# A change to a kernel

A Trainium2 kernel in raw Bass. Each change is traced through the code before it is run; then its result is given, and at the end why.

## The inputs

From the reference program:

~~~python
D_MODEL = 1024
BATCH = 1
SEQ = 1024
DEPTH = 2
DEC_BATCH = 8
DEC_SEQ = 8
PAST_LEN = 4096
PAGE_SIZE = 128
N_A = DEPTH // 2
N_B = DEPTH - N_A
CONV_W = 31
E_A = 2 * D_MODEL
HEAD_DIM = 64
N_HEADS = D_MODEL // HEAD_DIM
E_B = N_HEADS * HEAD_DIM
PLE_DIM = 256
Q_BLOCK = 128
F_BIAS_INIT = 3.0
EPS = 1e-6
kernel_name = 'yoco_conformer_fox_decode_step'
_drawn_inputs = setup_inputs
def setup_inputs(seed: int = 0) -> dict:
    key = jax.random.key(seed)
    ks = jax.random.split(key, 32)
    n_pages = PAST_LEN // PAGE_SIZE
    n_used = DEC_BATCH * n_pages
    n_pool = n_used + max(1, n_used // 4)
    f32 = jnp.float32
    def nrm(k, shape, scale):
        return jax.random.normal(k, shape, f32) * scale
    perm = jax.random.permutation(ks[0], n_pool)
    page_table = perm[:n_used].reshape(DEC_BATCH, n_pages).astype(jnp.int32)
    return {
        'x_prompt': nrm(ks[1], (BATCH, SEQ, D_MODEL), 1.0),
        'x_sample': nrm(ks[2], (DEC_BATCH, DEC_SEQ, D_MODEL), 1.0),
        'state_conv': nrm(ks[3], (N_A, DEC_BATCH, CONV_W - 1, E_A), 1.0),
        'cache_k': nrm(ks[4], (n_pool, PAGE_SIZE, N_HEADS, HEAD_DIM), 1.0),
        'cache_v': nrm(ks[5], (n_pool, PAGE_SIZE, N_HEADS, HEAD_DIM), 1.0),
        'cache_logf': jax.nn.log_sigmoid(F_BIAS_INIT + nrm(ks[6], (n_pool, PAGE_SIZE, N_HEADS), 1.0)),
        'page_table': page_table,
        'p_prompt': nrm(ks[7], (DEPTH, BATCH, SEQ, PLE_DIM), 1.0),
        'p_sample': nrm(ks[8], (DEPTH, DEC_BATCH, DEC_SEQ, PLE_DIM), 1.0),
        'a_norm': 1.0 + nrm(ks[9], (N_A, D_MODEL), 0.02),
        'a_w_in': nrm(ks[10], (N_A, D_MODEL, 3 * E_A), D_MODEL ** -0.5),
        'a_conv_w': nrm(ks[11], (N_A, CONV_W, E_A), CONV_W ** -0.5),
        'a_conv_b': nrm(ks[12], (N_A, E_A), 0.02),
        'a_ln_g': 1.0 + nrm(ks[13], (N_A, E_A), 0.02),
        'a_ln_b': nrm(ks[14], (N_A, E_A), 0.02),
        'a_w_out': nrm(ks[15], (N_A, E_A, D_MODEL), E_A ** -0.5),
        'kv_norm': 1.0 + nrm(ks[16], (D_MODEL,), 0.02),
        'kv_w': nrm(ks[17], (D_MODEL, 2 * E_B + N_HEADS), D_MODEL ** -0.5),
        'kv_k_norm': 1.0 + nrm(ks[18], (HEAD_DIM,), 0.02),
        'kv_f_bias': F_BIAS_INIT + nrm(ks[19], (N_HEADS,), 0.1),
        'b_norm': 1.0 + nrm(ks[20], (N_B, D_MODEL), 0.02),
        'b_w_q': nrm(ks[21], (N_B, D_MODEL, 2 * E_B), D_MODEL ** -0.5),
        'b_q_norm': 1.0 + nrm(ks[22], (N_B, HEAD_DIM), 0.02),
        'b_w_out': nrm(ks[23], (N_B, E_B, D_MODEL), E_B ** -0.5),
        'ple_w': nrm(ks[24], (DEPTH, PLE_DIM, D_MODEL), PLE_DIM ** -0.5),
        'ple_gate_w': nrm(ks[25], (DEPTH, D_MODEL, D_MODEL), D_MODEL ** -0.5),
    }
def setup_inputs(seed=0):
    import zlib
    import numpy as np
    out = dict(_drawn_inputs(seed))
    spreads = {}
    factors = {'cache_logf': 3.185,
     'a_conv_b': 4.768,
     'a_ln_g': 7.443,
     'a_ln_b': 8.0,
     'kv_norm': 2.84,
     'kv_k_norm': 2.833,
     'b_norm': 8.0,
     'b_q_norm': 8.0}
    for name, (base, spread) in spreads.items():
        noise = np.random.default_rng([zlib.crc32(name.encode()), seed]).standard_normal(out[name].shape)
        drawn = base * np.exp(spread * noise) if base else spread * noise
        out[name] = __import__('jax').numpy.asarray(drawn.astype(out[name].dtype))
    for name, factor in factors.items():
        out[name] = (out[name] * factor).astype(out[name].dtype)
    return out
~~~

## The kernel

This version passes the check below. Parts that the changes do not touch are left out, as marked.

~~~python
from contextlib import ExitStack
import concourse.bass as bass
from concourse import mybir
F32 = mybir.dt.float32
F32R = mybir.dt.float32r
BF16 = mybir.dt.bfloat16
I32 = mybir.dt.int32
ALU = mybir.AluOpType
ACT = mybir.ActivationFunctionType
AX_X = mybir.AxisListType.X
ds = bass.ds
P = 128
D = 1024
KD = D // P
SEQ = 1024
DB, DS = 8, 8
RS = DB * DS
R = SEQ + RS
RCH = [(0, 384), (384, 768), (768, R)]
# ... lines 20 to 23 left out
H, HD = 16, 64
PAIRS = H // 2
PLE = 256
EPS = 1e-6
PAST, PAGE = 4096, 128
NPG = PAST // PAGE
GP = 4
NG = NPG // GP
NQ = SEQ // P
USAMP = HIST + SEQ
SW = HIST + DS
UEXT = USAMP + DB * SW
# ... lines 36 to 42 stand in the diff
B_ID, B_MD, B_SD, B_SP, B_MN, B_BF, B_M4, B_N = 0, 128, 256, 384, 640, 1152, 1152, 1408
TILE = 4352
def atleast(eng, sem, value):
    if not isinstance(value, int) or value > 0:
        eng.wait_ge(sem, value)
def flat(ap):
    return ap.rearrange("p a n -> p (a n)")
def build(nc, xT, pT, wA, wO, wP, wB, wW, cw, est, cst, fcon, bcon, ck, cv, clf, ptab,
          yT, cpT, csT, kT, vR, lfT):
    zT = nc.dram_tensor("zT_scr", (NCH, P, R), F32, kind="Internal").ap()
    qT = nc.dram_tensor("qT_scr", (PAIRS, P, R), F32, kind="Internal").ap()
# ... lines 54 to 60 left out
    with ExitStack() as ctx:
        sbuf_base = (nc.sbuf_base + 31) // 32 * 32
        sbuf_end = nc.sbuf_usable_end
        class Map:
            def __init__(self, at):
                self.at = at
            def __call__(self, name, shape, dt=F32):
                n = 2 if dt == BF16 else 4
                for s in shape[1:]:
                    n *= s
                t = nc.alloc_sbuf_tensor_at(name, shape, dt, offset=self.at)
                self.at += (n + 31) // 32 * 32
                assert self.at <= sbuf_end, (name, self.at, sbuf_end)
                return t
# ... lines 75 to 80 stand in the diff
        FCON = m("FCON", [P, 3, P])
        IDENT, ONES, BONES = FCON[:, 0, :], FCON[:, 1, :], FCON[:, 2, :]
        PTAB = m("PTAB", [1, DB * NPG], I32)
# ... lines 84 to 88 left out
        CSUM = m("CSUM", [P, R])
        AS = m("AS", [P, R])
        CWT = [m(f"CWT{s}", [P, CW + 1]) for s in range(2)]
        at_h = m.at
        HH = m("HH", [P, KD, R], F32R)
        HL = m("HL", [P, KD, R], F32R)
        at_c = m.at
# ... lines 96 to 99 left out
        WL = [m(f"WL{s}", [P, SLOT], F32R) for s in range(2)]
# ... lines 101 to 129 left out
        GH = m("GH", [P, KD, R], F32R)
        GL = m("GL", [P, KD, R], F32R)
        m = Map(at_c + TILE)
        KC = [m(f"KC{s}", [P, R]) for s in range(2)]
        VR = Map(m.at)("VR", [P, R // P, P])
        SQ3 = m("SQ3", [P, R])
        KN = m("KN", [P, R])
# ... lines 137 to 144 stand in the diff
        PTD = [m(f"PTD{s}", [P, GP, P]) for s in range(2)]
        VNW = m("VNW", [RS, D])
        BCON = m("BCON", [P, B_BF], BF16)
        QDA = m("QDA", [P, DB, PAIRS, 32])
# ... lines 149 to 158 left out
        SMD = m("SMD", [P, NG + 1])
        GMD, NGM, RID = m("GMD", [P, 1]), m("NGM", [P, 1]), m("RID", [P, 1])
        TOT, ZERO = m("TOT", [P, 1]), m("ZERO", [P, 1])
# ... lines 162 to 167 stand in the diff
        QI = [m(f"QI{s}", [P, 2, P], F32R) for s in range(4)]
        QF = [m(f"QF{s}", [P, P]) for s in range(4)]
        KF = Map(at_c + 4 * GP * D)("KF", [P, SEQ])
# ... lines 171 to 175 left out
        KX = [Map(at_r)("KX0", [P, 2, SEQ], F32R), KX1]
        m = Map(at_r + 2 * SLOT * 4)
        KV += [m(f"KV{6 + s}", [P, GP // 2, D]) for s in range(2)]
        VP = [m("VP0", [P, NQ, P]), VP1]
# ... lines 180 to 183 left out
        KNW = m("KNW", [P, PAIRS, RS])
        OE = m("OE", [P, 2 * HD])
# ... lines 186 to 188 left out
        s_rawp = [sem(f"raw_by_pool{s}") for s in range(2)]
# ... lines 190 to 205 left out
        s_gh, s_gl, s_gain = sem("x2_hi"), sem("x2_lo"), sem("weights_gained")
        s_zx, s_fx = sem("z_scaled"), sem("fl_scaled")
        s_kc, s_sq3, s_n, s_rs, s_rc, s_kn, s_kst = (
            sem(x) for x in ("kvq_copy", "sq3", "norm_mm", "norm_sd", "norm_rstd", "normed", "kq_out"))
        s_tr, s_vr, s_vst, s_zc = (sem(x) for x in ("v_transposed", "v_rows", "v_out", "z_silu"))
        s_gst = [sem(f"g_out{s}") for s in range(2)]
        s_fl, s_f, s_fe, s_fst, s_fin = (sem(x) for x in ("fl", "logf_step", "logf_exp", "logf_out", "logf_in"))
        s_lfg, s_lfp, s_cum, s_pb, s_vres = (sem(x) for x in ("past_logf_gathered", "past_logf_in", "past_cum", "past_parts", "past_residual"))
        s_pst = [sem(f"past_out{s}") for s in range(2)]
        s_xs = sem("x2_moved")
# ... lines 216 to 221 left out
        s_pad2, s_bcon, s_qd, s_cb, s_fwd = (
# ... lines 223 to 226 left out
        s_dd, s_qn, s_sc, s_dmx, s_gm, s_ex, s_td, s_dv, s_rd, s_od, s_oe, s_to, s_os = (
# ... lines 228 to 233 stand in the diff
        def paired(eng, n, body):
# ... lines 235 to 241 left out
        def at(t, i):
# ... lines 243 to 245 left out
        def decode_rows(t):
            return t[:, SEQ:R].rearrange("p (b t) -> p b t", t=DS)
# ... lines 248 to 255 left out
        def bank(st, r):
            return PS[:, 3 * st + r, :]
# ... lines 258 to 266 left out
        def unit_bank(st, r):
            return PS[:, UNIT_BANKS[st][r], :]
# ... lines 269 to 292 stand in the diff
            due = T_UNITS + T_LEAD + (x + 1) * (T_END - T_UNITS - T_LEAD) / (N_SLOTS - 2)
            n = min(2 if done % 2 == 0 and done % T_B != 16 and due - done > 1.4 else 1 if due - done > 0.4 else 0,
# ... lines 295 to 319 left out
        def _(sp):
# ... lines 321 to 374 left out
            for m in range(KD):
                u = U_PLE + m
                raw(u, wP[0, m], u % 2, SLOT)
                if m == 2:
# ... lines 379 to 387 stand in the diff
                for kk in range(2):
                    j = NPG * b + GP * (t % NG) + 2 * (h % 2) + kk
                    page = sp.value_load(PTAB[0:1, j:j + 1], min_val=0, max_val=ck.shape[0] - 1)
                    if kk == 0:
                        if h == H_UNITS + 4:
                            sp.wait_ge(s_vst, 32 * PAIRS)
                            for x in range(2):
                                sp.wait_ge(s_gst[x], 16 * PAIRS // 2)
                        elif h == H_UNITS + 6:
                            sp.wait_ge(s_unit, U_W - U_OUT)
                        elif h >= H_UNITS + 8:
                            sp.wait_ge(s_dd, h - 7)
                        elif 4 <= h < H_UNITS + 4:
                            sp.wait_ge(s_dd, h - 3)
                    sp.dma_start(KV[s][:, kk, :], at(ck if t < NG else cv, page)).then_inc(s_kv[s], 16)
            def forget_store():
                sp.wait_ge(s_fl, 1)
                sp.dma_start(fS, FL[0:H, :]).then_inc(s_fst, 16)
# ... lines 406 to 408 left out
            def forget_logs():
                sp.wait_ge(s_f, 15)
                sp.dma_start(lfT.rearrange("h (a n) -> (h a) n", n=FCW), FC_F[:]).then_inc(s_fst, 16)
# ... lines 412 to 442 stand in the diff
                sp.dma_start(RAW[u % 2][:, 0:KD * P].rearrange("p (k n) -> p k n", n=P),
# ... lines 444 to 475 left out
        def colsum(pe, st, src, first=True, last=True, w=None):
            for r, (a, b) in enumerate(RCH):
                mm = pe.matmul(bank(st, r)[:, 0:b - a], ONES if w is None else w, src[:, a:b], start=first, stop=last)
            return mm
        @block.tensor
        def _(pe):
# ... lines 482 to 543 left out
            def main(u, st):
                w = u % 2
                pe.wait_ge(s_lo, u + 1)
                for k in range(KD):
                    if u == U_F:
                        pe.wait_ge(s_gl, k + 1)
                    if u == U_F and k == KD // 2:
                        pe.wait_ge(s_ss2, KD + 1)
                        pe.wait_ge(s_sgp, KD)
                        colsum(pe, 0, SS2).then_inc(s_st2, 1)
                    kk = slice(k * P, (k + 1) * P)
                    for r, (a, b) in enumerate(RCH):
                        out = unit_bank(st, r)[:, 0:b - a]
                        pe.matmul(out, WH[w][:, kk], GH[:, k, a:b], start=k == 0, stop=False)
                        pe.matmul(out, WH[w][:, kk], GL[:, k, a:b], start=False, stop=False)
                        mm = pe.matmul(out, WL[w][:, kk], GH[:, k, a:b], start=False, stop=k == KD - 1)
                    if k == KD - 1:
                        mm.then_inc(s_unit, 1)
                    i = tick_after(u, k)
                    if i is not None:
                        decode_tick(i)
# ... lines 565 to 574 stand in the diff
                    t = pe.transpose(PS[0:n, c // 4, (c % 4) * P:(c % 4 + 1) * P], KC[m % 2][:, c * P:c * P + n], IDENT)
                t.then_inc(s_tr, 1)
            def decode_tick(i):
                b, r = i // T_B, i % T_B
                if b == DB:
                    return
                if r < 16:
                    decode_scores(b, r // 2, r % 2)
                if 18 <= r < 34:
# ... lines 584 to 594 stand in the diff
                if r >= 17 and r % 2 and r < 33:
                    decode_transpose(b, (r - 17) // 2, ev)
            def decode_scores(b, t, x):
                h = 2 * (16 * b + t) + x
                if x == 0:
                    if t == 0:
# ... lines 601 to 609 stand in the diff
                    pe.matmul(PS[:, 4, :], BCON[0:96, B_SD:B_SD + P], CB[:, 512 * t:512 * t + 512], start=True, stop=False)
                for p in (0, 2, 4, 6, 1, 3, 5, 7):
                    j = p // 2
                    mm = pe.matmul(PS[32 * j:32 * j + 32, 4, 256 * x:256 * x + 256], QDA[:, b, p, :],
                                   KV[ring(h)][:, :, P * p:P * p + P], start=False, stop=x == 1 and p % 2 == 1)
                mm.then_inc(s_dd, 1)
            def new_scores(b, ev):
                atleast(pe, s_ev, ev)
# ... lines 618 to 623 stand in the diff
                for x in range(2):
                    for j in range(4):
                        p = 2 * j + x
                        mm = pe.matmul(PS[32 * j:32 * j + 32, 6, 0:RS], QDA[:, b, p, :], KNW[:, p, :],
                                       start=False, stop=x == 1)
                mm.then_inc(s_qn, 1)
            def heads_transpose(b, ev):
                atleast(pe, s_ev, ev)
                pe.wait_ge(s_oe, 2 * b + 2)
                if b < DB - 1:
                    pe.wait_ge(s_sc, 9 * b + 11)
                pe.transpose(PS[:, 6, 0:P], OE[:], IDENT).then_inc(s_to, 1)
            def new_transpose(b, ev):
                atleast(pe, s_ev, ev)
# ... lines 638 to 644 stand in the diff
                pe.wait_ge(s_dv, 9 * b + j + 1)
                atleast(pe, s_ev, ev)
                for kk in range(GP):
                    mm = pe.transpose(PS[:, 6, P * kk:P * kk + P], SC[:, 512 * j + P * kk:512 * j + P * kk + P], IDENT)
                mm.then_inc(s_td, 1)
            def decode_pv(b, j, x):
                h = 2 * (16 * b + NG + j) + x
                if x == 0:
                    pe.wait_ge(s_dv, 9 * b + j + 2)
                pe.wait_ge(s_kv[ring(h)], 32 * fills(h))
                if x == j == 0:
                    pe.wait_ge(s_sc, 9 * b + 9)
                for kk in (2 * x, 2 * x + 1):
# ... lines 658 to 675 stand in the diff
                pe.wait_ge(s_kc, 2 * PAIRS + m)
                main(U_V + m, 1)
# ... lines 678 to 766 left out
        def _(act):
            def hi(u, half_u, s, n=KD * P, conv=False, gained=False):
                if gained:
                    act.wait_ge(s_gain, u - U_F + 1)
                else:
                    act.wait_ge(s_raw[s], 16 * half_u + 16)
                if conv:
                    atleast(act, s_slot, conv_units(u - 2))
                else:
                    act.wait_ge(s_unit, u - 1 - U_OUT)
                act.activation(WH[s][:, 0:n], RAW[s][:, 0:n], ACT.Copy).then_inc(s_hi, 1)
# ... lines 778 to 882 left out
            def hi_next(u0, s, i, n=KD * P, gained=True, less=0):
                hi(u0 + 2 * i + s + 1, i + (u0 + s + 1) // 2 - less, (u0 + s + 1) % 2, n, gained=gained)
# ... lines 885 to 888 left out
            def p_hi(l):
                act.wait_ge(s_prin, 16 * (l + 1))
                for j in range(2):
                    act.activation(PLE_T[l][4][:, j, :], PLE_T[l][3][:, j, :], ACT.Copy).then_inc(s_ph, 1)
            def ple(l, u0):
# ... lines 894 to 900 stand in the diff
                        g = act.activation(PLE_T[l][6][:, a:b], bank(0, r)[:, 0:b - a], ACT.Sigmoid)
# ... lines 902 to 906 left out
            act.wait_ge(s_unit, U_PLE - U_OUT)
# ... lines 908 to 923 left out
            def weights_hi(u):
                if u < U_W:
                    hi(u, u // 2, u % 2, gained=True)
# ... lines 927 to 929 left out
            for r, (a, b) in enumerate(RCH):
                g = act.activation(RSTD2[:, a:b], bank(0, r)[:, 0:b - a], ACT.Sqrt, scale=1.0 / D,
                                   bias=CST[:, C_EPS:C_EPS + 1])
            g.then_inc(s_sd2, 1)
# ... lines 934 to 943 stand in the diff
                act.wait_ge(s_kc, p + 1)
# ... lines 945 to 959 stand in the diff
                act.activation(KC[m % 2][:], KC[m % 2][:], ACT.Silu).then_inc(s_zc, 1)
            def decode_tick(i):
                b, r = i // T_B, i % T_B
                if b == DB:
# ... lines 964 to 970 stand in the diff
                    atleast(act, s_rd, 2 * b - 1)
                    dec_exp(NG)
# ... lines 973 to 979 stand in the diff
                act.wait_ge(s_qn, b + 1)
# ... lines 981 to 989 stand in the diff
            def probs_out(b, j):
# ... lines 991 to 994 left out
                act.activation(PTD[j % 2][:], PS[:, 6, :].rearrange("p (k n) -> p k n", n=P),
                               ACT.Copy).then_inc(s_dv, 1)
                if j < NG - 1:
                    dec_exp(j + 1)
            def dec_exp(c):
                a, e = (512 * c, 512 * c + 512) if c < NG else (PAST, PAST + RS)
                act.activation(SC[:, a:e], SC[:, a:e], ACT.Exp, bias=NGM[:],
                               accum_out=SMD[:, c:c + 1]).then_inc(s_ex, 1)
# ... lines 1003 to 1010 stand in the diff
                    norm(p - 1)
# ... lines 1012 to 1014 left out
            for m in range(2 * PAIRS):
# ... lines 1016 to 1018 left out
                weights_hi(u + 1)
                if m < 2:
# ... lines 1021 to 1030 stand in the diff
                n = P * (order[x % 16 // 2] + 1)
                act.wait_ge(s_nm, x + 1)
                atleast(act, s_trp, evacs(x - 2))
                act.activation(PP[hl][:, 0:n], PS[:, 2 * hl:2 * hl + 2, :].rearrange("p a n -> p (a n)")[:, 0:n],
                               ACT.Exp, bias=NMX[hl][:], accum_out=SMP[hl][:]).then_inc(s_p, 1)
            def prompt_evac(x):
                n = P * (order[x % 16 // 2] + 1)
                atleast(act, s_pv, NQ * (x // 16) + x % 16 // 2)
                for c in range((n + 511) // 512):
                    a, e = 512 * c, min(n, 512 * c + 512)
# ... lines 1041 to 1047 stand in the diff
                early, late = ticks_of[x]
                if early is not None:
# ... lines 1050 to 1062 left out
            for k in range(PAIRS):
# ... lines 1064 to 1071 left out
                act.activation(OH[:, k, :], OPA[:, k, :], ACT.Copy).then_inc(s_oh, 1)
            for m in range(KD):
# ... lines 1074 to 1080 stand in the diff
            act.dma_start(PLE_T[1][3][:], pT[1]).then_inc(s_prin, 16)
            p_hi(1)
            ple(1, U_TAIL)
        @block.gpsimd
        def _(pool):
# ... lines 1086 to 1141 left out
            def gains(u):
# ... lines 1143 to 1152 stand in the diff
            def lo_next(u0, s, i, n=KD * P):
                lo(u0 + 2 * i + s + 1, (u0 + s + 1) % 2, n)
            def add2(m):
                pool.wait_ge(s_sq2, m + 1)
                pool.wait_ge(s_ss2, m + 1)
                pool.tensor_tensor(SS2[:], SS2[:], SQ2[:], ALU.add).then_inc(s_ss2, 1)
# ... lines 1159 to 1179 left out
            gains(U_F + 1)
            add2(KD - 1)
# ... lines 1182 to 1188 stand in the diff
            def store_v(m):
                cols = slice(m * P, m * P + P)
                pool.wait_ge(s_vr, m + 1)
                pool.dma_start(vR[0:SEQ, cols].rearrange("(c p) n -> p c n", p=P), VR[:]).then_inc(s_vst, 16)
                pool.dma_start(vR[SEQ:R, cols], VNW[:, cols]).then_inc(s_vst, 16)
# ... lines 1194 to 1210 left out
            def next_past_bias(b):
                if 0 < b < DB:
                    pool.wait_ge(s_dd, 32 * b - 16)
                    load_past_bias(b)
            def forget_out():
                pool.wait_ge(s_f, F_STEPS)
                pool.dma_start(cPr.rearrange("x h n -> h x n"), FPB[:, :, 0:SEQ]).then_inc(s_fpo, 16)
                pool.dma_start(cNw.rearrange("x h n -> h x n"), FPB[:, :, SEQ:R]).then_inc(s_fpo, 16)
            def new_bias():
                pool.wait_ge(s_fpo, 32)
                for x in range(3):
                    pool.dma_start(CB[32 * x:32 * x + H, PAST:PAST + RS], cNw[x]).then_inc(s_fwd, 16)
# ... lines 1223 to 1231 stand in the diff
            def load_keys(b):
# ... lines 1233 to 1239 stand in the diff
                    constants()
                if p == 3:
                    bias_pad()
                if p == 5:
                    pool.wait_ge(s_pad2, 2)
# ... lines 1245 to 1259 stand in the diff
                if m == 0:
                    store_v(PAIRS - 1)
                else:
                    store_g(m - 1)
# ... lines 1264 to 1273 stand in the diff
                pool.wait_ge(s_q[b % 2], 64 * (b // 2 + 1))
                hi, lo = KX[b % 2][:, 0, :], KX[b % 2][:, 1, :]
                pool.tensor_copy(hi, KF[:]).then_inc(s_ks, 1)
                pool.wait_ge(s_ks, 2 * b + 1)
                pool.tensor_tensor(lo, KF[:], hi.bitcast(F32), ALU.subtract).then_inc(s_ks, 1)
# ... lines 1279 to 1282 left out
            def split_queries(q):
                pool.wait_ge(s_qi[q % 4], 16 * (q // 4 + 1))
                hi, lo = QI[q % 4][:, 0, :], QI[q % 4][:, 1, :]
# ... lines 1286 to 1341 left out
        def _(dve):
# ... lines 1343 to 1456 left out
            dve.reciprocal(RSTD2[:], RSTD2[:]).then_inc(s_inv, 1)
            dve.wait_ge(s_inv, 3)
            def scaled(out, u, st, done, p=P):
                dve.wait_ge(s_unit, u + 1 - U_OUT)
                for r, (a, b) in enumerate(RCH):
# ... lines 1462 to 1474 stand in the diff
                if m == 0:
# ... lines 1476 to 1501 left out
            def forget_logs():
                dve.wait_ge(s_f, 12)
                dve.scalar_tensor_tensor(out=A, in0=A, scalar=1.0, in1=E, op0=ALU.add, op1=ALU.mult).then_inc(s_f, 1)
                dve.wait_ge(s_f, 13)
                dve.tensor_scalar(S, F, 0.0, 1.0, ALU.min, ALU.mult).then_inc(s_f, 1)
                dve.wait_ge(s_f, 14)
                dve.scalar_tensor_tensor(out=F, in0=A, scalar=-2.0, in1=S, op0=ALU.mult, op1=ALU.add).then_inc(s_f, 1)
# ... lines 1509 to 1515 left out
            def forget_parts(xs):
                for x in xs:
                    dve.wait_ge(s_f, 17 + 2 * x)
                    dve.tensor_copy(FPB[:, x, :], C).then_inc(s_f, 1)
                    if x < 2:
                        dve.wait_ge(s_f, 18 + 2 * x)
# ... lines 1522 to 1544 stand in the diff
            def row_max(b):
                dve.wait_ge(s_dmx, 9 * (b + 1))
                dve.tensor_reduce(GMD[:], MXD[:], AX_X, ALU.max).then_inc(s_gm, 1)
                dve.wait_ge(s_gm, 2 * b + 1)
# ... lines 1549 to 1582 stand in the diff
                    forget_minus()
# ... lines 1584 to 1592 left out
                if p == PAIRS + 3:
# ... lines 1594 to 1603 stand in the diff
                    if m == 0:
# ... lines 1605 to 1613 left out
            def prompt_max(x):
                hl = x % 2
# ... lines 1616 to 1690 left out
    rows = np.concatenate([x_prompt[0], x_sample.reshape(RS, D)], 0)
# ... lines 1692 to 1707 left out
    eps = np.full((P, 1), EPS, np.float32)
# ... lines 1709 to 1720 left out
        for hl in range(2):
# ... lines 1722 to 1760 left out
~~~

## The check

Each version is built for the chip and then run in the instruction-level simulator with its race detector on. The run must end, and the outputs must be finite and agree with the reference within bounds. A version can fail by a data race, a semaphore race, a deadlock, NaN or inf, wrong values, a read of memory that it has not written, or a refusal by the build. The simulator fills memory that was never written with NaN and refuses most reads of bytes that still belong to an earlier tile.

## Change 1, to the kernel above

~~~diff
--- before.py
+++ after.py
@@ -36,7 +36,7 @@
 NT = 9
 NV = CW - NT
 SLOT = 10 * P
-U_CONV, U_OUT, U_PLE, U_F, U_K, U_Q, U_V, U_Z, U_W, U_TAIL = 0, 48, 64, 72, 73, 81, 89, 97, 105, 113
+U_CONV, U_OUT, U_PLE, U_F, U_Q, U_K, U_V, U_Z, U_W, U_TAIL = 0, 48, 64, 72, 73, 81, 89, 97, 105, 113
 F_STEPS = 22
 FCW = H * R // P
 C_AN, C_KN, C_BN, C_LG, C_LB, C_K2, C_Q2, C_FB, C_EPS, C_EPQ, C_N = 0, 8, 16, 24, 40, 56, 57, 58, 59, 60, 61
@@ -75,6 +75,7 @@
         def sem(name):
             return ctx.enter_context(nc.semaphore(name))
         PS = ctx.enter_context(nc.psum_tensor("PS", [P, 8, 512], F32))
+        NCHAIN = PS[:, 0:3, :].rearrange("p a n -> p (a n)")[:, 0:R]
         CHAIN = PS[:, 5:8, :].rearrange("p a n -> p (a n)")[:, 0:R]
         m = Map(sbuf_base)
         CST = m("CST", [P, C_N])
@@ -137,8 +138,7 @@
         FC_F, FC_E, FC_S, FC_A = [m(f"FC{x}", [P, FCW]) for x in range(4)]
         m = Map(at_c + 25728)
         SC = Map(m.at)("SC", [P, PAST + P])
-        RS3 = m("RS3", [P, R])
-        FL = m("FL", [P, R])
+        FL = Map(m.at + 4 * (PAST + P - R))("FL", [P, R])
         m = Map(at_c + 25728 + 4 * (PAST + P))
         CB = m("CB", [96, PAST + RS], BF16)
         BRAW, FPB = Map(m.at)("BRAW", [P, B_BF]), Map(m.at)("FPB", [H, 3, R], BF16)
@@ -162,6 +162,9 @@
         PTN = m("PTN", [RS, P])
         OD = m("OD", [P, 4 * HD])
         assert m.at <= at_h
+        m = Map(at_c + 4 * TILE)
+        PTN0, OE0, OT0 = m("PTN0", [RS, P]), m("OE0", [P, 2 * HD]), m("OT0", [P, HD])
+        RID0 = m("RID0", [P, 1])
         M4 = Map(at_c + 5 * GP * D)("M4", [P, B_N - B_M4])
         CP = [Map(at_c + 21632 + 2 * SEQ * s)(f"CP{s}", [96, SEQ], BF16) for s in range(2)]
         m = Map(at_h + KD * R * 4)
@@ -228,6 +231,7 @@
             sem(x) for x in ("pages_used", "new_scores", "sc_copied", "group_max", "dec_max", "dec_exp",
                              "d_transposed", "ptd", "dec_sum", "dec_o", "dec_o_heads",
                              "dec_o_t", "dec_o_done"))
+        s_fn, s_fo = sem("first_new_mm"), sem("first_new_steps")
         s_oz, s_y = sem("oz"), sem("x3")
         s_braw, s_end = sem("masks_in"), sem("y_out")
         block = ctx.enter_context(nc.Block())
@@ -269,24 +273,26 @@
         def wb(u):
             if u == U_F:
                 return 2 * PAIRS
-            if u < U_Q:
-                return u - U_K
-            if u < U_V:
+            if u < U_K:
                 return 2 * PAIRS + 1 + u - U_Q
-            return PAIRS + u - U_V if u < U_Z else 3 * PAIRS + 1 + u - U_Z
+            if u < U_Z:
+                return u - U_K if u < U_V else PAIRS + u - U_V
+            return 3 * PAIRS + 1 + u - U_Z
         def gain_of(u):
-            return C_KN if u < U_Q or U_V <= u < U_Z else C_BN
+            return C_KN if u == U_F or U_K <= u < U_Z else C_BN
         T_B = 36
-        def unit_ticks(u):
-            if u < U_V + 2:
-                return 0, 0
-            return (4 * (u - U_V - 2), 4) if u < U_Z else (24 + 6 * (u - U_Z), 6)
-        SPOTS = {0: (), 4: (1, 3, 5, 7), 6: (1, 2, 3, 5, 6, 7)}
+        UNIT_TICKS = (0, 2, 2, 2, 2, 2, 2, 3) + (0, 1, 6, 6, 7, 7, 7, 7) + (8,) * PAIRS
+        SPOTS = {0: (), 1: (7,), 2: (3, 7), 3: (2, 5, 7), 4: (1, 3, 5, 7), 5: (1, 3, 4, 6, 7), 6: (1, 2, 3, 5, 6, 7),
+                 7: (1, 2, 3, 4, 5, 6, 7), 8: (0, 1, 2, 3, 4, 5, 6, 7)}
         def tick_after(u, k):
-            first, n = unit_ticks(u)
-            return first + SPOTS[n].index(k) if k in SPOTS[n] else None
-        T_UNITS, T_LEAD, T_END = 24 + 6 * PAIRS, 4, T_B * DB + 4
-        H_UNITS = 32 * T_UNITS // T_B
+            if u < U_K:
+                return None
+            spots = SPOTS[UNIT_TICKS[u - U_K]]
+            return sum(UNIT_TICKS[:u - U_K]) + spots.index(k) if k in spots else None
+        NEW_AT = (15,) + (1,) * (DB - 1)
+        I_FIRST = T_B + 32
+        T_UNITS, T_LEAD, T_END = sum(UNIT_TICKS), 4, T_B * DB + 4
+        H_UNITS = sum(i % T_B < 16 or 18 <= i % T_B < 34 for i in range(T_UNITS)) // 4 * 4
         N_SLOTS, N_STEPS = 16 * PAIRS, 16 * DB
         ticks_of, done = [], T_UNITS + T_LEAD
         for x in range(N_SLOTS):
@@ -379,9 +385,6 @@
                     sp.wait_ge(s_lfg, 16 * NPG * DB)
                     sp.wait_ge(s_unit, U_PLE - U_OUT)
                     sp.dma_start(LFP[:], lfG).then_inc(s_lfp, 16)
-            def store_normed(p):
-                sp.wait_ge(s_kn, p + 1)
-                sp.dma_start(kT[p] if p < PAIRS else qT[p - PAIRS], KN[:]).then_inc(s_kst, 16)
             def pages(h):
                 g, s = h // 2, ring(h)
                 b, t = g // 16, g % 16
@@ -412,31 +415,23 @@
             def forget_back():
                 sp.wait_ge(s_fst, 32)
                 sp.dma_start(FL[0:H, :], lfT).then_inc(s_fin, 16)
-            for u in range(U_F, U_V):
+            for u in range(U_F, U_K):
                 raw(u, wB[wb(u)], u % 2)
                 if u == U_F + 2:
                     sp.wait_ge(s_x2, KD)
                     sp.dma_start(xS, X2[:]).then_inc(s_xs, 16)
-                if u == U_K + 4:
+                if u == U_Q + 4:
                     forget_store()
-                if u == U_K + 5:
+                if u == U_Q + 5:
                     forget_compact()
-                if u >= U_K + 5:
-                    store_normed(u - U_K - 5)
-                if u == U_K + 7:
-                    sp.wait_ge(s_xs, 16)
-                    sp.wait_ge(s_gl, KD)
-                    pages(0)
-                    pages(1)
-                if u == U_K + 9:
-                    pages(2)
-                    pages(3)
-                if u == U_K + 10:
-                    forget_logs()
-                if u == U_K + 11:
-                    forget_back()
-            for p in range(U_V - U_K - 5, 2 * PAIRS):
-                store_normed(p)
+            sp.wait_ge(s_xs, 16)
+            sp.wait_ge(s_gl, KD)
+            pages(0)
+            pages(1)
+            forget_logs()
+            forget_back()
+            pages(2)
+            pages(3)
             def raw_out(m):
                 u = U_W + m
                 sp.wait_ge(s_lo, u - 1)
@@ -565,10 +560,12 @@
                         decode_side(i, 0)
             def norm(p):
                 pe.wait_ge(s_sq3, p + 1)
-                atleast(pe, s_rs, p)
-                colsum(pe, 0, SQ3, w=BONES).then_inc(s_n, 1)
+                atleast(pe, s_kn, p)
+                for a, b in ((0, 512), (512, 1024), (1024, R)):
+                    mm = pe.matmul(NCHAIN[:, a:b], BONES, SQ3[:, a:b], start=True, stop=True)
+                mm.then_inc(s_n, 1)
             def transposes(m):
-                pe.wait_ge(*((s_rs, 2 * PAIRS) if m == 0 else (s_vr, m)))
+                pe.wait_ge(*((s_kn, 2 * PAIRS) if m == 0 else (s_vr, m)))
                 pe.wait_ge(s_kc, 2 * PAIRS + m + 1)
                 for c in range((R + P - 1) // P):
                     n = min(P, R - c * P)
@@ -584,11 +581,16 @@
                     decode_pv(b, (r - 18) // 2, r % 2)
             def decode_side(i, ev):
                 b, r = i // T_B, i % T_B
-                if r == 3 and b > 0:
+                if r == 3 and b > 1:
                     heads_transpose(b - 1, ev)
                 if b == DB:
                     return
-                if r == 1:
+                if i == I_FIRST:
+                    first_new()
+                if i == I_FIRST + 2:
+                    pe.wait_ge(s_oe, 2)
+                    pe.transpose(PS[:, 6, 0:P], OE0[:], IDENT).then_inc(s_to, 1)
+                if r == NEW_AT[b]:
                     new_scores(b, ev)
                 if r == 16:
                     new_transpose(b, ev)
@@ -601,9 +603,9 @@
                         atleast(pe, s_od, b)
                         pe.wait_ge(s_cb, 48 * (b + 1))
                     else:
-                        pe.wait_ge(s_sc, 9 * b + (1 if t == 1 else t + 1))
+                        pe.wait_ge(s_sc, 9 * b + (t if t == 1 or b == 0 else t + 1))
                     if h == 0:
-                        pe.wait_ge(s_qd, 2 * PAIRS)
+                        pe.wait_ge(s_qd, PAIRS)
                         pe.wait_ge(s_bcon, 1)
                 pe.wait_ge(s_kv[ring(h)], 32 * fills(h))
                 if x == 0:
@@ -618,6 +620,9 @@
                 atleast(pe, s_dv, 9 * b)
                 if b == 0:
                     pe.wait_ge(s_fwd, 48)
+                    pe.wait_ge(s_qd, 2 * PAIRS)
+                if b == 2:
+                    pe.wait_ge(s_os, 1)
                 out = PS[:, 6, 0:RS]
                 pe.matmul(out, BCON[0:96, B_SD:B_SD + P], CB[:, PAST:PAST + RS], start=True, stop=False)
                 pe.matmul(out, BCON[:, B_ID:B_ID + P], BCON[:, B_MN + RS * b:B_MN + RS * b + RS], start=False, stop=False)
@@ -638,7 +643,8 @@
                 if b == 0:
                     pe.wait_ge(s_pad2, 3)
                 pe.wait_ge(s_ex, 9 * b + 1)
-                atleast(pe, s_os, b)
+                if b > 1:
+                    pe.wait_ge(s_os, b)
                 pe.transpose(PS[:, 6, 0:P], SC[:, PAST:PAST + P], IDENT).then_inc(s_td, 1)
             def decode_transpose(b, j, ev):
                 pe.wait_ge(s_ex, 9 * b + j + 2)
@@ -658,18 +664,25 @@
                     for y in range(4):
                         mm = pe.matmul(PS[32 * y:32 * y + 32, 4, 0:4 * HD], PTD[j % 2][:, kk, 32 * y:32 * y + 32],
                                        KV[ring(h)][:, kk - 2 * x, 4 * HD * y:4 * HD * y + 4 * HD],
-                                       start=j == 0 and kk == 0, stop=False)
-                if x == 1 and j == NG - 1:
+                                       start=j == 0 and kk == 0, stop=b == 0 and j == NG - 1 and kk == GP - 1)
+                if x == 1 and j == NG - 1 and b > 0:
                     pe.wait_ge(s_vr, PAIRS)
                     for y in range(4):
                         mm = pe.matmul(PS[32 * y:32 * y + 32, 4, 0:4 * HD], PTN[:, 32 * y:32 * y + 32],
                                        VNW[:, 4 * HD * y:4 * HD * y + 4 * HD], start=False, stop=True)
                 mm.then_inc(s_dd, 1)
+            def first_new():
+                pe.wait_ge(s_vr, PAIRS)
+                pe.wait_ge(s_dv, 18)
+                for y in range(4):
+                    mm = pe.matmul(PS[32 * y:32 * y + 32, 6, 0:4 * HD], PTN0[:, 32 * y:32 * y + 32],
+                                   VNW[:, 4 * HD * y:4 * HD * y + 4 * HD], start=True, stop=True)
+                mm.then_inc(s_fn, 1)
             pe.wait_ge(s_t2, KD)
             main(U_F, 1)
             for p in range(2 * PAIRS):
                 pe.wait_ge(*((s_fx, 1) if p == 0 else (s_kc, p)))
-                main(U_K + p, 1)
+                main(U_Q + p, 1)
                 if p > 0:
                     norm(p - 1)
             for m in range(PAIRS):
@@ -894,7 +907,7 @@
                 def unit(m, s, i):
                     end = isinstance(m, int) and m == KD - 1
                     if not (end and l == 1):
-                        hi_next(u0, s, i, KD * P if end else SLOT, gained=end, less=PAIRS * l)
+                        hi_next(u0, s, i, KD * P if end else SLOT, gained=end, less=3 * PAIRS // 2 * l)
                     act.wait_ge(s_gate, KD * l + m + 1)
                     atleast(act, s_t2, KD * l + m)
                     for r, (a, b) in enumerate(RCH):
@@ -934,10 +947,8 @@
             def norm(p):
                 act.wait_ge(s_n, p + 1)
                 atleast(act, s_kn, p)
-                scale, eps = (1.0 / HD, C_EPS) if p < PAIRS else (1.0, C_EPQ)
-                for r, (a, b) in enumerate(RCH):
-                    g = act.activation(RS3[:, a:b], bank(0, r)[:, 0:b - a], ACT.Sqrt, scale=scale,
-                                       bias=CST[:, eps:eps + 1])
+                scale, eps = (1.0, C_EPQ) if p < PAIRS else (1.0 / HD, C_EPS)
+                g = act.activation(NCHAIN, NCHAIN, ACT.Sqrt, scale=scale, bias=CST[:, eps:eps + 1])
                 g.then_inc(s_rs, 1)
             def square3(p):
                 atleast(act, s_n, p)
@@ -945,15 +956,15 @@
                 act.activation(SQ3[:], KC[p % 2][:], ACT.Square).then_inc(s_sq3, 1)
             def sample_columns(p):
                 act.wait_ge(s_kn, p + 1)
-                if p == PAIRS:
+                act.dma_start(qT[p] if p < PAIRS else kT[p - PAIRS], KN[:]).then_inc(s_kst, 16)
+                if p == 0:
                     act.wait_ge(s_pad2, 1)
-                if p < PAIRS:
-                    i = act.activation(KNW[:, p, :], KN[:, SEQ:R], ACT.Copy)
+                if p >= PAIRS:
+                    i = act.activation(KNW[:, p - PAIRS, :], KN[:, SEQ:R], ACT.Copy)
                 else:
-                    j = p - PAIRS
                     for hl in range(2):
-                        rows, c = slice(HD * hl, HD * hl + HD), 16 * (j % 2) + DS * hl
-                        i = act.activation(QDA[rows, :, j, c:c + DS], decode_rows(KN)[rows], ACT.Copy)
+                        rows, c = slice(HD * hl, HD * hl + HD), 16 * (p % 2) + DS * hl
+                        i = act.activation(QDA[rows, :, p, c:c + DS], decode_rows(KN)[rows], ACT.Copy)
                 i.then_inc(s_qd, 1)
             def silu(m):
                 act.wait_ge(s_zx, m + 1)
@@ -964,7 +975,7 @@
                     return
                 if r < 16 and r % 2:
                     scores_out(b, r // 2)
-                if r == 1:
+                if r == NEW_AT[b]:
                     new_out(b)
                 if r == 16:
                     act.wait_ge(s_gm, 2 * b + 2)
@@ -973,7 +984,9 @@
                     dec_exp(0)
                     act.wait_ge(s_td, 9 * b + 1)
                     atleast(act, s_dd, 32 * b)
-                    act.activation(PTN[:], PS[0:RS, 6, 0:P], ACT.Copy).then_inc(s_dv, 1)
+                    if b == 0:
+                        act.wait_ge(s_kst, 32 * PAIRS)
+                    act.activation(PTN[:] if b else PTN0[:], PS[0:RS, 6, 0:P], ACT.Copy).then_inc(s_dv, 1)
                 if r >= 17 and r % 2 and r < 33:
                     probs_out(b, (r - 17) // 2)
             def new_out(b):
@@ -981,9 +994,8 @@
                 atleast(act, s_td, 9 * b)
                 act.activation(SC[:, PAST:PAST + RS], PS[:, 6, 0:RS], ACT.Copy).then_inc(s_sc, 1)
             def scores_out(b, t):
-                if b == t == 0:
+                if b == 0 and t == 6:
                     act.wait_ge(s_f, F_STEPS)
-                    act.wait_ge(s_kn, 2 * PAIRS)
                 act.wait_ge(s_dd, 32 * b + 2 * t + 2)
                 atleast(act, s_td, 9 * b)
                 act.activation(SC[:, 512 * t:512 * t + 512], PS[:, 4, :], ACT.Copy).then_inc(s_sc, 1)
@@ -1003,8 +1015,14 @@
             def forget_exp():
                 act.wait_ge(s_f, 1)
                 act.activation(FC_E[:], FC_E[:], ACT.Exp).then_inc(s_fe, 1)
+            def ticks(u):
+                for k in range(KD):
+                    i = tick_after(u, k)
+                    if i is not None:
+                        decode_tick(i)
             for p in range(2 * PAIRS):
-                weights_hi(U_K + p + 1)
+                weights_hi(U_Q + p + 1)
+                ticks(U_Q + p)
                 if p >= 2:
                     sample_columns(p - 2)
                 if p >= 1:
@@ -1021,10 +1039,7 @@
                     sample_columns(2 * PAIRS - 2 + m)
                 if m == 0:
                     norm(2 * PAIRS - 1)
-                for k in range(KD):
-                    i = tick_after(u, k)
-                    if i is not None:
-                        decode_tick(i)
+                ticks(u)
             silu(PAIRS - 1)
             def prompt_exp(x):
                 hl = x % 2
@@ -1041,7 +1056,7 @@
                     act.wait_ge(s_trp, evacs(x, c))
                     act.activation(PT[x % 2][:, a:e], PS[:, 5 + c, 0:e - a], ACT.Copy).then_inc(s_ev, 1)
             def weights_out(u):
-                hi(u, u // 2 - PAIRS, u % 2)
+                hi(u, u // 2 - 3 * PAIRS // 2, u % 2)
             for i in range(T_UNITS, T_UNITS + T_LEAD):
                 decode_tick(i)
             for x in range(N_SLOTS):
@@ -1074,7 +1089,7 @@
                 if m < KD - 2:
                     weights_out(U_W + m + 2)
                 if m == KD - 2:
-                    hi(U_TAIL, U_TAIL // 2 - PAIRS, U_TAIL % 2, SLOT)
+                    hi(U_TAIL, U_TAIL // 2 - 3 * PAIRS // 2, U_TAIL % 2, SLOT)
                 act.wait_ge(s_y, m + 1)
                 act.activation(PLE_T[1][1][:, m, :], X3[:, m, :], ACT.Copy).then_inc(s_xh, 1)
             act.wait_ge(s_unit, U_TAIL - U_OUT)
@@ -1143,10 +1158,10 @@
                 if u >= U_W:
                     return
                 col = gain_of(u)
-                if u < U_V:
+                if u < U_K:
                     pool.wait_ge(s_raw[u % 2], 16 * (u // 2) + 16)
                 else:
-                    pool.wait_ge(s_rawp[u % 2], 16 * ((u - U_V) // 2) + 16)
+                    pool.wait_ge(s_rawp[u % 2], 16 * ((u - U_K) // 2) + 16)
                 w = RAW[u % 2][:, 0:KD * P].rearrange("p (k m) -> p k m", m=P)
                 g = CST[:, col:col + KD].unsqueeze(2).to_broadcast([P, KD, P])
                 pool.tensor_tensor(w, w, g, ALU.mult).then_inc(s_gain, 1)
@@ -1182,7 +1197,7 @@
             def weights(u):
                 if u + 1 < U_W:
                     lo(u + 1, (u + 1) % 2)
-                if U_V <= u + 3 < U_W:
+                if U_K <= u + 3 < U_W:
                     pool.wait_ge(s_lo, u + 2)
                     pool.dma_start(RAW[(u + 3) % 2][:, 0:KD * P], wB[wb(u + 3)]).then_inc(s_rawp[(u + 3) % 2], 16)
                 gains(u + 2)
@@ -1223,9 +1238,11 @@
             def late_pads():
                 pool.wait_ge(s_kst, 32 * PAIRS)
                 pool.dma_start(M4[:], bcon[:, B_M4:B_N]).then_inc(s_braw, 16)
-                pool.memset(SC[:, PAST + RS:], 0.0).then_inc(s_pad2, 1)
                 for s in range(2):
                     pool.memset(CP[s][:], 0.0).then_inc(s_pad2, 1)
+            def scores_pad():
+                pool.wait_ge(s_f, F_STEPS)
+                pool.memset(SC[:, PAST + RS:], 0.0).then_inc(s_pad2, 1)
             def load_bias(b):
                 for x in range(3):
                     pool.dma_start(CP[b % 2][32 * x:32 * x + 2, :], cPr[x, 2 * b:2 * b + 2, :]).then_inc(s_q[b % 2], 16)
@@ -1233,7 +1250,7 @@
                 pool.dma_start(KF[:], kT[b, :, 0:SEQ]).then_inc(s_q[b % 2], 16)
             weights(U_F)
             for p in range(2 * PAIRS):
-                weights(U_K + p)
+                weights(U_Q + p)
                 if p == 0:
                     constants_in()
                 if p == 1:
@@ -1245,15 +1262,16 @@
                     load_past_bias(0)
                 if p == PAIRS + 4:
                     forget_out()
+                    scores_pad()
                 if p == PAIRS + 6:
                     new_bias()
             for m in range(PAIRS):
                 weights(U_V + m)
                 if m > 0:
                     store_v(m - 1)
+                if m == 2:
+                    late_pads()
                 if m == 3:
-                    late_pads()
-                if m == 6:
                     next_past_bias(1)
             for m in range(PAIRS):
                 weights(U_Z + m)
@@ -1264,10 +1282,11 @@
                 if m == 2:
                     pool.wait_ge(s_pad2, 5)
                     load_bias(0)
-                if m == 5:
-                    next_past_bias(2)
+                if m in (0, 4):
+                    next_past_bias(2 + m // 4)
             pool.wait_ge(s_lo, U_W)
             pool.wait_ge(s_vst, 32 * PAIRS)
+            pool.wait_ge(s_os, 1)
             load_keys(0)
             store_g(PAIRS - 1)
             def split_keys(b):
@@ -1462,13 +1481,13 @@
                     i = dve.tensor_tensor(out[0:p, a:b], unit_bank(st, r)[0:p, 0:b - a], RSTD2[0:p, a:b], ALU.mult)
                 i.then_inc(done, 1)
             def norm(p):
-                gain = C_K2 if p < PAIRS else C_Q2
+                gain = C_Q2 if p < PAIRS else C_K2
                 dve.wait_ge(s_rs, p + 1)
-                dve.reciprocal(RS3[:], RS3[:]).then_inc(s_rc, 1)
+                dve.reciprocal(NCHAIN, NCHAIN).then_inc(s_rc, 1)
                 dve.wait_ge(s_rc, p + 1)
                 atleast(dve, s_kst, 16 * p)
                 atleast(dve, s_qd, p)
-                dve.scalar_tensor_tensor(out=KN[:], in0=KC[p % 2][:], scalar=CST[:, gain:gain + 1], in1=RS3[:],
+                dve.scalar_tensor_tensor(out=KN[:], in0=KC[p % 2][:], scalar=CST[:, gain:gain + 1], in1=NCHAIN,
                                          op0=ALU.mult, op1=ALU.mult).then_inc(s_kn, 1)
             def rows_first(m):
                 dve.wait_ge(s_tr, m + 1)
@@ -1522,23 +1541,27 @@
                         dve.tensor_tensor(C, C, FPB[:, x, :], ALU.subtract).then_inc(s_f, 1)
             def decode_tick(i):
                 b, r = i // T_B, i % T_B
-                if r == 3 and b > 0:
+                if r == 3 and b > 1:
                     decode_heads(b - 1)
+                if i == I_FIRST + 3:
+                    decode_heads(0)
                 if b == DB:
                     return
+                if i == I_FIRST:
+                    first_new()
                 if r < 16 and r % 2:
                     group_max(b, r // 2)
-                if r == 1:
+                if r == NEW_AT[b]:
                     new_max(b)
                 if r == 15:
                     row_max(b)
                 if r == 33:
                     decode_out(b)
             def new_max(b):
-                dve.wait_ge(s_sc, 9 * b + 2)
+                dve.wait_ge(s_sc, 9 * b + (2 if b else 9))
                 dve.tensor_reduce(MXD[:, NG:NG + 1], SC[:, PAST:PAST + RS], AX_X, ALU.max).then_inc(s_dmx, 1)
             def group_max(b, t):
-                dve.wait_ge(s_sc, 9 * b + (1 if t == 0 else t + 2))
+                dve.wait_ge(s_sc, 9 * b + (t + 1 if t == 0 or b == 0 else t + 2))
                 if t == 0:
                     atleast(dve, s_gm, 2 * b - 1)
                 dve.tensor_reduce(MXD[:, t:t + 1], SC[:, 512 * t:512 * t + 512], AX_X, ALU.max).then_inc(s_dmx, 1)
@@ -1549,34 +1572,58 @@
                 atleast(dve, s_ex, 9 * b)
                 dve.tensor_scalar(NGM[:], GMD[:], -1.0, 0.0, ALU.mult, ALU.add).then_inc(s_gm, 1)
             def decode_out(b):
+                rid = RID if b else RID0
                 dve.wait_ge(s_ex, 9 * b + 9)
-                dve.tensor_reduce(RID[:], SMD[:], AX_X, ALU.add).then_inc(s_rd, 1)
+                if b == 0:
+                    dve.wait_ge(s_kst, 32 * PAIRS)
+                dve.tensor_reduce(rid[:], SMD[:], AX_X, ALU.add).then_inc(s_rd, 1)
                 dve.wait_ge(s_rd, 2 * b + 1)
-                dve.reciprocal(RID[:], RID[:]).then_inc(s_rd, 1)
+                dve.reciprocal(rid[:], rid[:]).then_inc(s_rd, 1)
                 dve.wait_ge(s_rd, 2 * b + 2)
                 dve.wait_ge(s_dd, 32 * b + 32)
                 if b == 0:
                     dve.wait_ge(s_braw, 32)
-                dve.scalar_tensor_tensor(out=OD[:], in0=PS[:, 4, 0:4 * HD], scalar=RID[:], in1=M4[:],
+                dve.scalar_tensor_tensor(out=OD[:], in0=PS[:, 4, 0:4 * HD], scalar=rid[:], in1=M4[:],
                                          op0=ALU.mult, op1=ALU.mult).then_inc(s_od, 1)
                 dve.wait_ge(s_od, b + 1)
-                atleast(dve, s_to, b)
-                dve.tensor_reduce(OE[:, 0:HD], OD[:].rearrange("p (g d) -> p d g", d=HD), AX_X,
+                if b > 1:
+                    dve.wait_ge(s_to, b)
+                dst = OE if b else OE0
+                dve.tensor_reduce(dst[:, 0:HD], OD[:].rearrange("p (g d) -> p d g", d=HD), AX_X,
                                   ALU.add).then_inc(s_oe, 1)
+                if b == 0:
+                    return
                 dve.wait_ge(s_oe, 2 * b + 1)
                 dve.tensor_copy(OE[:, HD:2 * HD], OE[:, 0:HD]).then_inc(s_oe, 1)
+            def first_new():
+                dve.wait_ge(s_fn, 1)
+                dve.wait_ge(s_oe, 1)
+                dve.scalar_tensor_tensor(out=OD[:], in0=PS[:, 6, 0:4 * HD], scalar=RID0[:], in1=M4[:],
+                                         op0=ALU.mult, op1=ALU.mult).then_inc(s_fo, 1)
+                dve.wait_ge(s_fo, 1)
+                dve.tensor_reduce(OT0[:], OD[:].rearrange("p (g d) -> p d g", d=HD), AX_X, ALU.add).then_inc(s_fo, 1)
+                dve.wait_ge(s_fo, 2)
+                dve.tensor_tensor(OE0[:, 0:HD], OE0[:, 0:HD], OT0[:], ALU.add).then_inc(s_fo, 1)
+                dve.wait_ge(s_fo, 3)
+                dve.tensor_copy(OE0[:, HD:2 * HD], OE0[:, 0:HD]).then_inc(s_oe, 1)
             def decode_heads(b):
                 dve.wait_ge(s_to, b + 1)
                 for x in range(2):
                     src = PS[HD * x:HD * x + HD, 6, 0:P].rearrange("p (j x q) -> p j x q", x=2, q=DS)[:, :, x, :]
                     o = dve.tensor_copy(OS[HD * x:HD * x + HD, :, DS * b:DS * b + DS], src)
                 o.then_inc(s_os, 1)
+            def ticks(u):
+                for k in range(KD):
+                    i = tick_after(u, k)
+                    if i is not None:
+                        decode_tick(i)
             scaled(FL, U_F, 1, s_fx, H)
             dve.wait_ge(s_fx, 1)
             dve.tensor_scalar(C, C, CST[0:H, C_FB:C_FB + 1], None, ALU.add).then_inc(s_fl, 1)
             for p in range(2 * PAIRS):
+                ticks(U_Q + p)
                 atleast(dve, s_kn, p - 1)
-                scaled(KC[p % 2], U_K + p, 1, s_kc)
+                scaled(KC[p % 2], U_Q + p, 1, s_kc)
                 if p > 0:
                     norm(p - 1)
                 if p == 3:
@@ -1594,10 +1641,7 @@
                     forget_parts((2,))
             for m in range(2 * PAIRS):
                 u = U_V + m
-                for k in range(KD):
-                    i = tick_after(u, k)
-                    if i is not None:
-                        decode_tick(i)
+                ticks(u)
                 if m < PAIRS:
                     dve.wait_ge(*((s_kn, 2 * PAIRS - 1 + m) if m < 2 else (s_tr, m - 1)))
                     scaled(KC[m % 2], u, 1, s_kc)
~~~

### Trace

1. Hunks in order.
- U_Q/U_K swap: Q units are 73–80, K 81–88, V 89–96, Z 97–104.
- NCHAIN: PSUM banks 0–2, replaces RS3.
- FL moves to the tail of SC.
- PTN0, OE0, OT0, RID0 at at_c+4·TILE; new semaphores s_fn, s_fo.
- wb, gain_of, UNIT_TICKS, SPOTS, tick_after, NEW_AT, I_FIRST, T_UNITS, H_UNITS.
- SP: K/Q stores removed, raw loads end at U_K, pages regrouped.
- PE: norm into NCHAIN, transposes wait on s_kn, tick and score waits altered, first_new added.
- ACT: raw counts use 3·PAIRS//2, norm in place, stores in sample_columns, ticks(u) also in the K/Q loop.
- Pool: raw loads from U_K, scores_pad split off, late_pads earlier, s_os wait before load_keys.
- DVE: norm on NCHAIN, b=0 ordering, first_new, ticks in the K/Q loop.

2. Weight order. `wb`: Q units give 17..24, K 0..7, V 8..15, Z 25.., the same blocks as before. `gain_of` gives C_KN for F, K and V and C_BN for Q and Z. norm uses C_Q2/C_EPQ for p<8 and stores qT there. These agree.

3. Raw counts. Pool loads units 81..104, 24 units, 12 per parity. `gains(81)` waits s_rawp[1] at 16, `gains(82)` waits s_rawp[0] at 16, `gains(83)` waits s_rawp[1] at 32. ACT subtracts 3·8//2 = 12 from u//2 for the later SP loads. The counts match.

4. NCHAIN. The pieces 0–512, 512–1024 and 1024–1088 each lie in one bank. PE waits `s_kn` ≥ p, ACT waits `s_n` p+1, DVE waits `s_rs` p+1. Could the scalar_tensor_tensor read two PSUM tensors? Its in0 is KC in SBUF, so PSUM supplies one tensor input, which the Trainium skill's PSUM page allows on VectorE. The next norm cannot overwrite before `.then_inc(s_kn, 1)`.

5. FL in SC. FL covers SC columns 4224−1088 = 3136 up to 4224. Scores t=0..5 end at column 3072, before it. t=6 ends at 3584 and waits `s_f` F_STEPS; scores_pad waits the same value. New scores of b=0 follow t=7 on ACT. The aliasing is guarded.

6. The b=0 temporaries. PTN0 through RID0 take 512+512+256+32 = 1312 bytes at at_c+17408, inside KN. ACT and DVE both wait `s_kst` 32·PAIRS = 256 before writing them. KF spans at_c+16384 to at_c+20480 and overlaps them; `pool.wait_ge(s_os, 1)` precedes load_keys(0), and s_os follows the transpose of OE0. first_new in bank 6 waits `s_dv` 18, which is the last probability copy of b=1 (9·1+9). Those uses are ordered.

7. s_sc for b=0: scores t give 1..8 and new_out gives 9. group_max waits t+1, new_max waits 9, PE waits t. For b>0 the old numbering stands. Consistent.

8. Ticks placed by hand. UNIT_TICKS[0] = 0 belongs to U_K = 81, so that unit has none. UNIT_TICKS[1] = 2 belongs to unit 82, with SPOTS[2] = (3, 7): ticks 0 and 1 come after k=3 and k=7 of main(82). Unit 82 is U_Q + 9, so p = 9 in the loops of PE, ACT and DVE. The ACT loop now reads
`weights_hi(U_Q + p + 1)`, `ticks(U_Q + p)`, `if p >= 2: sample_columns(p - 2)`.

9. Does tick 0 have its queries by then? On PE, tick 0 is decode_scores(0, 0, 0), h = 0, with `pe.wait_ge(s_qd, PAIRS)`, so s_qd ≥ 8. s_qd rises by one at the end of each sample_columns call (`i.then_inc(s_qd, 1)`), and DVE's `atleast(dve, s_qd, p)` and PE's total of 2·PAIRS fit one rise per p. The eighth rise is therefore sample_columns(7).

ACT trips: p=2 runs sample_columns(0) and s_qd becomes 1; p=8 runs sample_columns(6) and s_qd becomes 7. At p=9, ticks(82) comes first. Tick 0 (r=0) issues nothing on ACT. Tick 1 (r=1) calls scores_out(0, 0), which waits `act.wait_ge(s_dd, 32 * b + 2 * t + 2)`, that is s_dd ≥ 2. sample_columns(7) stands after it in the same queue.

10. Can s_dd reach 2 another way? It rises in decode_scores and decode_pv on PE. The first such matmul is h=0, behind the s_qd ≥ 8 wait. Thus ACT waits for s_dd 2, PE waits for s_qd 8, and the eighth s_qd rise lies behind ACT's own wait. ACT's queue is strict FIFO by the Trainium skill's TensorE page, so it cannot pass.

Does PE reach that wait? main(82) runs after `s_kc` 9, which is DVE's scaled at p=8 and is free of ticks. It may stall earlier, but it cannot get past tick 0. DVE at p=9 likewise blocks in group_max(0, 0) on s_sc 1, which ACT gives only after scores_out. No left-out line can break this unless it raises s_qd or s_dd elsewhere; the printed waits count 16 rises from sixteen calls.

11. A second place: sample_columns(0) at ACT p=2 waits `s_pad2` ≥ 1. Pool calls bias_pad at p=3, after lo(U_Q+4), which needs ACT's p=3 conversion. Whether the QDA memset sits in bias_pad is in left-out lines, so this stays undecided. It too would be a hang, and an earlier one.

12. Weighing. Layout, aliasing and numbering hold where printed. The cycle of steps 8–10 depends on no timing: ACT's tick 1 of b=0 is queued ahead of the eighth query copy that PE's tick 0 demands. The forecast is a deadlock at unit U_K+1, met before any output could be compared.

Verdict before the run: it deadlocks (chance of passing: 4 in 100).

### Result

The version deadlocked.

~~~text
DeadlockException: Deadlock detected!
simulate(): machine quiescent with 8 timeline(s) still parked — deadlock:
  Core 0: PE waits for ACT, ACT waits for PE.
  The program has branches, so an instruction said to be still to come may never run.
  Core 0: PE is stuck at I-12642 (EventSemaphore, just before kernel.py:612): sample_kq (Sem219) is 7 and must be >= 8. ACT I-22576 (Activation, kernel.py:967) would add 1, but comes 3 instructions after I-22572, where ACT is stuck; 8 more instructions would add to it.
  Core 0: ACT is stuck at I-22572 (Activation, kernel.py:1001): pages_used (Sem234) is 0 and must be >= 2. PE I-12651 (Matmult, kernel.py:615) would add 1, but comes 9 instructions after I-12642, where PE is stuck; 255 more instructions would add to it.
  Core 0: SP is stuck at I-29234 (FusedRegOps, just before kernel.py:405): pages_used (Sem234) is 0 and must be >= 1. PE I-12651 (Matmult, kernel.py:615) would add 1, but comes 9 instructions after I-12642, where PE is stuck; 255 more instructions would add to it.
  Core 0: PL is stuck at I-24804 (TensorTensor, kernel.py:1103): whi (Sem114) is 84 and must be >= 85. ACT I-22585 (Activation, kernel.py:790) would add 1, but comes 9 instructions after I-22572, where ACT is stuck; 34 more instructions would add to it.
  Core 0: DVE is stuck at I-26853 (TensorReduce, kernel.py:1567): sc_copied (Sem236) is 0 and must be >= 1. ACT I-22572 (Activation, kernel.py:1001) would add 1, but ACT is stuck at it; 71 more instructions would add to it
~~~

## Trying a fix

Steps 9 and 10 found this cycle: PE holds sample_kq (`s_qd`) at 7 of 8, while ACT waits for pages_used (`s_dd`) 2 inside `ticks(U_Q + p)` at p = 9, ahead of `sample_columns(7)`. Issuing the column copy before the ticks breaks it.

~~~diff
--- before.py
+++ after.py
@@ -1023,7 +1023,7 @@
             for p in range(2 * PAIRS):
                 weights_hi(U_Q + p + 1)
-                ticks(U_Q + p)
                 if p >= 2:
                     sample_columns(p - 2)
+                ticks(U_Q + p)
                 if p >= 1:
                     norm(p - 1)
~~~

At p = 9 the eighth copy needs only `s_kn` 8, which DVE's norm(7) gives at p = 8, so PE's tick 0 can start. No count changes, and the V loop already copies before its ticks. The run got past step 11's `s_pad2` wait, since `s_qd` reached 7. The remaining risk is a later fault: the aliased temporaries, b=0's new steps, or the left-out Pool calls that load later past biases. Chance of passing: 66 in 100.

The patched version passed the check.

The pass bears out that with the copy ahead of the ticks the cycle is gone and no later fault shows in the check; the patched version was not run on a chip. The patch cures the fault and leaves `UNIT_TICKS` alone. In ACT's queue the ticks of a K unit now stand behind that trip's `s_kn` wait and query or key copy.

## Why change 1 failed

On an in-order queue, whatever another engine needs from that queue before it can satisfy one of the queue's waits has to be issued ahead of that wait. The rule comes from the code's queue order and the message. Before the change, `unit_ticks` placed no tick before `U_V + 2`, and ACT issued its last two copies at m = 0 and m = 1 of the V loop, so all copies preceded the first tick.

The Trainium skill's TensorE page says ScalarE's queue is strict FIFO, and its hang guide says that unsatisfiable waits hang, so a chip would hang too (not run).

The trace in hindsight. The forecast was right, and steps 8 to 10 decided it. Step 10's count of sixteen rises fits the message: 7 done, the one named, and "8 more instructions would add to it".

Step 11 rested on left-out lines and left open whether `s_pad2` hangs at p=2. The failing run settles it: seven rises mean that `sample_columns(0)` had passed that wait. The failing run did not test the layout and numbering checks of steps 4 to 7 to the end; the patched version, which passed with the same layout and counts, bears them out in the simulator.

To carry over. When work with waits is interleaved into another loop, list for each wait what the awaited engine must first receive from the same queue, and count how much of it that queue has issued by then. A rise that the awaited engine needs first, that no other engine gives, and that is queued behind the wait closes a cycle.
